# A change to a kernel

A Trainium2 kernel in raw Bass. Each change is traced through the code before it is run; then its result is given, and at the end why.

## The inputs

From the reference program:

~~~python
D_MODEL = 1024
BATCH = 1
SEQ = 256
DEPTH = 1
HEAD_DIM = 64
N_HEADS_DIL = 8
N_HEADS_MOBA = 8
N_HEADS_SELF = N_HEADS_DIL + N_HEADS_MOBA
DIL_WIDTH = N_HEADS_DIL * HEAD_DIM
MOBA_WIDTH = N_HEADS_MOBA * HEAD_DIM
MIX_WIDTH = DIL_WIDTH + MOBA_WIDTH
DILATION_PAIRS = ((128, 1), (512, 4), (2048, 16))
MOBA_BLOCK = 256
MOBA_TOPK = 3
MOBA_QCHUNK = 16
N_BUCKETS = 32
MAX_DISTANCE = 2048
N_MEM = 256
N_HEADS_MEM = 4
HEAD_DIM_MEM = D_MODEL // N_HEADS_MEM
D_FF = 2816
CONV_WIDTH = 3
EPS = 1e-6
NEG_INF = -1e30
DEPTH_2 = 2
CTX_LEN = 256
GRID_W = 64
NA_WIDTH = D_MODEL // 2
NA_HEADS = NA_WIDTH // HEAD_DIM
NA_WIN_ROWS = 8
NA_WIN_COLS = 16
NA_QCB = 16
NA_KCB = 32
RW_WIDTH = D_MODEL // 4
RW_HEADS = RW_WIDTH // HEAD_DIM
RW_DECAY_RANK = 64
RW_A_RANK = 64
RW_GATE_RANK = 128
RW_LORA = RW_DECAY_RANK + RW_A_RANK + RW_GATE_RANK
RW_IN = 3 * RW_WIDTH + 2 * RW_LORA
RW_GN_EPS = 64e-5
CV_WIDTH = D_MODEL // 4
CV_CONV_LEN = 31
MIX_WIDTH_2 = NA_WIDTH + RW_WIDTH + CV_WIDTH
def setup_inputs(seed=0):
    out = dict(first_inputs(seed))
    for name, value in second_inputs(seed + 1).items():
        if name != "x":
            out[name + "_2"] = value
    return out
def setup_inputs(seed=0):
    import zlib
    import numpy as np
    out = dict(_drawn_inputs(seed))
    spreads = {}
    factors = {'g_out_dil': 3.897,
     'g_out_moba': 4.06,
     'g_cross': 8.0,
     'g_mem': 8.0,
     'g_ffn': 3.938,
     'conv_b': 4.537,
     'norm1_g_2': 5.891,
     'norm2_g_2': 11.057,
     'na_rpb_2': 31.826,
     'rw_w2_2': 4.67,
     'rw_k_k_2': 43.776,
     'rw_k_a_2': 3.961,
     'rw_gn_g_2': 64.0,
     'rw_gn_b_2': 64.0,
     'cv_dw_b_2': 59.266,
     'cv_ln_g_2': 51.504,
     'cv_ln_b_2': 64.0,
     'final_g_2': 8.4}
    for name, (base, spread) in spreads.items():
        noise = np.random.default_rng([zlib.crc32(name.encode()), seed]).standard_normal(out[name].shape)
        drawn = base * np.exp(spread * noise) if base else spread * noise
        out[name] = jnp.asarray(drawn.astype(out[name].dtype))
    for name, factor in factors.items():
        out[name] = (out[name] * factor).astype(out[name].dtype)
    return out
~~~

## The kernel

This version passes the check below. Parts that the changes do not touch are left out, as marked.

~~~python
import math
from contextlib import ExitStack
import numpy as np
import concourse.bass as bass
from concourse import mybir
F32 = mybir.dt.float32
U32 = mybir.dt.uint32
ALU = mybir.AluOpType
ACT = mybir.ActivationFunctionType
AX_X = mybir.AxisListType.X
P = 128
SEQ = 256
# ... lines 13 to 18 left out
D_FF = 2816
# ... lines 20 to 39 left out
TILE_K = 4
CTX = slice(0, SEQ)
LAT = slice(SEQ, T2)
BOTH = slice(0, T2)
def rel_bucket_of(n):
    half = N_BUCKETS // 2
# ... lines 46 to 72 left out
        before = (row < col) if d == 0 else (row > col)
# ... lines 74 to 99 left out
    def __init__(self, sem):
        self.sem, self.base = sem, 0
    def at(self, n):
        return self.base + n
    def advance(self, n):
        self.base += n
    def part(self, n):
        mine = Counted(self.sem)
        mine.base = self.base
        self.base += n
        return mine
class Arena:
    def __init__(self, tensor, size):
        self.tensor, self.size, self.used = tensor, size, {}
# ... lines 114 to 117 left out
        at = 0
# ... lines 119 to 124 left out
        self.used[name] = (at, n)
# ... lines 126 to 133 left out
    def free(self, *names):
        for n in names:
            del self.used[n]
    def split(self, name, *parts):
        at, n = self.used.pop(name)
        for part, size in parts:
# ... lines 140 to 151 left out
    def __init__(self, pr, layer, first, n, tiles=None):
        self.pr, self.first, self.n, self.layer = pr, first, n, layer
        self.w = pr.ins["mod_w_2"][layer]
        self.tiles = pr.arena.take("mod_tiles", 2, self.HALF, GROUP) if tiles is None else tiles
        self.sums = pr.arena.take("mod_sums", n, 2, GROUP)
        self.picks = pr.arena.take("mod_picks", 2 * self.ROWS)
        self.rows = pr.arena.take("mod_rows", GROUP)
        self.full = [pr.counted(f"mod_tile{i}_full").part(16 * n) for i in range(2)]
        self.step = pr.counted("mod_sum_step").part(DT * n)
        self.picked, self.added = pr.counted("mod_picks_set").part(2), pr.counted("mod_rows_added").part(1)
# ... lines 162 to 166 left out
    def load_half(self, pool, i):
        if i < 2 * self.n:
            if i >= 2:
                pool.wait_ge(self.step.sem, self.step.at(self.HALF * (i - 1)))
            c, r = (self.first + i // 2) * GROUP, (i % 2) * self.HALF * P
            src = self.w[r:r + self.HALF * P, c:c + GROUP].rearrange("(k p) n -> p k n", p=P)
            pool.dma_start(self.tiles[:, i % 2], src).then_inc(self.full[i % 2].sem, 16)
    def set_picks(self, dve):
        nc, one = self.pr.nc, self.ROWS - 1
# ... lines 176 to 179 left out
        for half in range(2):
# ... lines 181 to 197 left out
        nc, one, n = self.pr.nc, self.ROWS - 1, 2 * self.n
# ... lines 199 to 215 left out
        nc, pr, half = self.pr.nc, self.pr, self.n // 2
# ... lines 217 to 219 left out
        src = bank.rearrange("p (j e c m) -> p e m j c", j=4, e=2, c=2)
# ... lines 221 to 228 left out
    def close(self):
        if not self.freed:
            self.free()
    def free(self):
        self.pr.arena.free("mod_tiles", "mod_sums", "mod_picks", "mod_rows")
        self.freed = True
# ... lines 235 to 239 left out
        for other in others:
# ... lines 241 to 243 left out
class Recurrence:
    LAST = 7
    SWAPPED = {1: (0, 0, 0, 0), 2: (0, 1, 0, 1), 3: (0, 1, 1, 0), 4: (0, 1, 0, 1), 5: (0, 1, 1, 0), 6: (0, 1, 0, 1)}
# ... lines 247 to 249 left out
        self.pr, self.nc = pr, pr.nc
# ... lines 251 to 254 left out
        self.A = [ar.take(f"A{i}", 8, 4, CHUNK) for i in range(2)]
# ... lines 256 to 262 left out
        self.made, self.masked, self.picked, self.seeded = c("pairs_made"), c("pairs_masked"), c("level_picked"), c("xt_seeded")
        self.xcut = c("x_cut")
        self.bkturned, self.bkmoved, self.wsum, self.wmoved = c("bk_turned"), c("bk_moved"), c("w_summed"), c("w_moved")
# ... lines 266 to 269 left out
    def close(self):
        for q, n in ((self.made, 8), (self.masked, 16), (self.picked, 24), (self.seeded, 8), (self.xcut, 4),
                     (self.bkturned, 8), (self.bkmoved, 8), (self.wsum, 4), (self.wmoved, 8), (self.xpair, 4),
                     (self.hs, 40), (self.hm, 40), (self.xs, 40), (self.xm, 40), (self.dsum, 8), (self.dmoved, 8), (self.usum, 8),
                     (self.umoved, 8), (self.ysum, 2 * (4 - self.first_out)), (self.ymoved, 2 * (4 - self.first_out)), (self.ssum, 7),
                     (self.stepped, 8), (self.carried, 7)):
            q.advance(n)
        self.pr.arena.free("state", "A0", "A1", "XTX0", "XTX1", "N", "H", "btok0", "btok1", "W0", "W1", "Dm", "U")
    def tile(self, s):
        return (s, s ^ 1)
    def chunk(self, s, d, h):
        t = self.tile(s)[d] * P + h * CHUNK
        return slice(t, t + CHUNK)
# ... lines 283 to 286 left out
    def out(self, s):
        return s >= self.first_out
# ... lines 289 to 325 left out
        made = order[0] + order[1]
# ... lines 327 to 342 left out
    def solve_pe(self, pe, s):
        if s == 4:
            return
        nc, A = self.nc, self.A[s % 2]
        B = self.pr.bank[0:4]
        kinds = 2 if self.out(s) else 1
        rows = [self.rows(h) for h in range(2)]
# ... lines 350 to 397 left out
    def solve_dve(self, dve, s):
        if s == 4:
            return
        nc, A, XT = self.nc, self.A[s % 2], self.XT[s % 2]
        B = self.pr.bank[0:4]
# ... lines 403 to 424 left out
        halves = lambda x: x.rearrange("p g (i t) -> p g i t", i=2)
# ... lines 426 to 432 left out
    def solve_act(self, act, s):
# ... lines 434 to 436 left out
        B = self.pr.bank[0:4]
# ... lines 438 to 466 left out
        nc, A, XT, N = self.nc, self.A[s % 2], self.XT[s % 2], self.N
        pairs = A[:, :, 0].rearrange("p (d h) t -> p d h t", d=2)
        rows = lambda lv: N[:, lv % 2].rearrange("p (d h) t -> p d h t", d=2)
# ... lines 470 to 489 left out
        nc, A, XT, btok = self.nc, self.A[s % 2], self.XT[s % 2], self.btok[s % 2]
        E, Y = self.pr.bank[4:6], self.pr.bank[6:8]
        tile, out, rows = self.tile(s), self.out(s), self.rows
# ... lines 493 to 546 left out
        flat = lambda x: x.rearrange("p (b i) t -> p b (i t)", b=2)
# ... lines 548 to 568 left out
        at = [2 * self.tile(s)[d] + self.half(d, c) for d in range(2)]
# ... lines 570 to 590 left out
        self.pr, self.nc, self.banks, self.before = pr, pr.nc, banks, before
        self.made = pr.counted("out_tile_made")
        self.emptied = {n: pr.counted(f"out_tile_emptied_by_{n}") for n in ("vector", "scalar")}
        self.tiles = []
        self.first = w = pr.taken
# ... lines 596 to 603 left out
        pr.taken = w
    def moved(self, t, engine):
        return self.emptied[engine].at(sum(1 for x in self.tiles[:t + 1] if x[3] == engine))
    def bank(self, t):
        return self.banks[t % len(self.banks)]
    def tensor(self, pe):
        for t, (g, w, j, _, _) in enumerate(self.tiles):
# ... lines 611 to 630 left out
    def vector(self, dve):
        yield
        for t, (_, _, _, engine, evac) in enumerate(self.tiles):
            if engine == "vector":
                dve.wait_ge(self.made.sem, self.made.at(t + 1))
                evac(dve, self.bank(t)).then_inc(self.emptied["vector"].sem, 1)
            yield
    def scalar(self, act):
        yield
        for t, (_, _, _, engine, evac) in enumerate(self.tiles):
            if engine == "scalar":
                act.wait_ge(self.made.sem, self.made.at(t + 1))
                evac(act, self.bank(t)).then_inc(self.emptied["scalar"].sem, 1)
            yield
    def close(self):
        self.made.advance(len(self.tiles))
        for name, q in self.emptied.items():
            q.advance(sum(1 for x in self.tiles if x[3] == name))
class Preparation:
    ORDER = (8, 9, 4, 5, 6, 7, 0, 1, 2, 3)
# ... lines 651 to 654 left out
        self.pr, self.nc, self.layer, self.n = pr, pr.nc, layer, n_phases
        self.B, self.lead = banks, lead
# ... lines 657 to 659 left out
        one = 2 * (SEQ + 2)
        self.pad = [kms[:, i * one:(i + 1) * one].rearrange("p (s t) -> p s t", s=2) for i in range(self.PAD)]
        self.ns, self.nt = len(seqs), T2 - seqs[0].start
        self.half = CV_LEN // 2
# ... lines 664 to 678 left out
        ar, both = self.pr.arena, range(2)
# ... lines 680 to 686 left out
        self.kk, self.sq = self.sh[:, 8:10], self.zr[0][:, :, 0]
# ... lines 688 to 692 left out
    def close(self):
        for q, n in ((self.landed, 16 * 7), (self.edged, 2), (self.cleared, 1), (self.step, 20), (self.lora, 2), (self.ranked, 2), (self.opened, 2),
                     (self.granked, 2), (self.gated, 2), (self.turned, 2), (self.vmoved, 2), (self.chain, self.chain.count), (self.exps, 2),
                     (self.ex, 2), (self.ksq, 1), (self.ksum, 2), (self.kinv, 1), (self.rooted, 1), (self.bready, 2), (self.bsum, 1),
                     (self.tap, CV_LEN), (self.cvsum, 2), (self.cvroot, 1), (self.cvdone, 1), (self.cvst, 1), (self.cvvar, 1), (self.cvinv, 1)):
            q.advance(n)
        self.pr.arena.free("sh_v", "ld1", "a0", "a1")
# ... lines 700 to 722 left out
            gates = self.pr.counted("out_tile_emptied_by_scalar")
# ... lines 724 to 739 left out
        nc, pr, sh, B = self.nc, self.pr, self.sh, self.B
        restart, w2a2, g2 = self.tables
        for _ in range(self.lead):
# ... lines 743 to 778 left out
        nc, pr, B = self.nc, self.pr, self.pr.bank[4:8]
# ... lines 780 to 799 left out
        nc, pr = self.nc, self.pr
# ... lines 801 to 813 left out
        nc, pr, sh, B = self.nc, self.pr, self.sh, self.B
        for _ in range(self.lead):
# ... lines 816 to 851 left out
        for dst, src in self.loads:
            act.dma_start(dst, src).then_inc(self.landed.sem, 16)
    def gpsimd(self, pool):
        self.nc.gpsimd.memset(self.h, 0.0).then_inc(self.cleared.sem, 1)
        for edge in (0, SEQ + 1):
            for pad in self.pad:
                last = self.nc.gpsimd.memset(pad[:, :, edge:edge + 1], 0.0)
            last.then_inc(self.edged.sem, 1)
    def vector(self, dve, lin):
        nc, pr, sh, B, layer = self.nc, self.pr, self.sh, self.B, self.layer
# ... lines 862 to 871 left out
        for _ in range(self.lead):
# ... lines 873 to 957 left out
        nc, pr, v = self.nc, self.pr, self.sh[:, 4:6]
        B, n = self.pr.bank[4:8], self.marks["bonus"]
# ... lines 960 to 979 left out
        nc, pr, layer, n = self.nc, self.pr, self.layer, self.marks["bonus"]
        half = self.nt // 2
# ... lines 982 to 999 left out
class HeadsOut:
    LATE = (4, 5)
    def __init__(self, pr, layer, y, gate, bonus, banks):
        self.pr, self.nc, self.layer, self.y, self.gate, self.bonus, self.banks = pr, pr.nc, layer, y, gate, bonus, banks
        self.t0, self.nt = (2, 2) if layer else (0, 4)
        self.n = 4 * self.nt
        self.sq, self.sums = pr.arena.take("sq", 2, self.nt * RW_WIDTH), pr.arena.take("head_sums", 2, 3, self.n)
        self.o = pr.arena.take("o", 4, self.nt * P)
        self.rows = [y[:, d, self.t0:4].rearrange("p t n -> p (t n)") for d in range(2)]
# ... lines 1009 to 1012 left out
    def free(self):
        self.pr.arena.free("sq", "head_sums", "o", "ytok", "gate0", "gate1", "ld0")
    def vector(self, dve):
        nc, sums, rows, sq, o = self.nc, self.sums, self.rows, self.sq, self.o
# ... lines 1017 to 1019 left out
        tok = slice(self.t0 * P, T2)
# ... lines 1021 to 1054 left out
    def scalar(self, act):
        nc, sums = self.nc, self.sums
# ... lines 1057 to 1066 left out
    def close(self):
        for q, k in ((self.mean, 4), (self.centred, 2), (self.squared, 2), (self.var, 6), (self.rooted, 2), (self.normed, 2),
                     (self.turned, 4), (self.gained, 4), (self.summed, 4)):
            q.advance(k)
class Linear:
    def __init__(self, pr, groups, loads=(), side=None, side_at=(), heads=None, side_banks=(0, 1), between=None, ahead=None):
        self.between, self.ahead = between or {}, ahead or {}
        self.pr, self.nc, self.groups, self.loads, self.side, self.heads = pr, pr.nc, groups, loads, side, heads
        self.side_banks = side_banks
        self.held = pr.counted("held_group_made").part(self.kept(len(groups) - 1))
        self.landed = pr.counted("next_loads_landed").part(16 * len(loads))
        self.evs = {n: pr.counted(f"banks_emptied_by_{n}").part(self.emptied(len(groups) - 1, n)) for n in ("vector", "scalar")}
        self.first = t = pr.taken
# ... lines 1080 to 1087 left out
        pr.taken = self.end = t
        self.used = pr.tile_used.part(self.end - self.first)
        pr.release += [(self.used.sem, self.used.at(i + 1)) for i in range(self.end - self.first)]
        self.sums = [[s for s, at in enumerate(side_at) if at == gi] for gi in range(len(groups))]
# ... lines 1092 to 1097 left out
    def wait_made(self, eng, gi):
        if self.groups[gi].get("held"):
            eng.wait_ge(self.held.sem, self.held.at(self.kept(gi)))
        else:
            eng.wait_ge(self.used.sem, self.used.at(self.ends[gi] - self.first))
    def wait_emptied(self, eng, gi):
        for name in self.groups[gi]["evac"]:
            eng.wait_ge(self.evs[name].sem, self.evs[name].at(self.emptied(gi, name)))
# ... lines 1106 to 1109 left out
        return fn
    def tensor(self, pe):
        nc, pr, groups, side = self.nc, self.pr, self.groups, self.side
        for gi, g in enumerate(groups):
# ... lines 1114 to 1119 stand in the diff
            if gi in self.ahead:
                self.ahead[gi](pe)
            total = g["rows"] // P
            passes = g.get("passes", (None,))
            for n_pass, tok in enumerate(passes):
                k0 = 0
                for i in range(self.start[gi], self.ends[gi]):
# ... lines 1127 to 1133 stand in the diff
                        if parts[1]:
                            self.heads.tensor(pe)
                        for n_part, ks in enumerate(parts):
                            if n_part and ks:
                                self.heads.wait_gated(pe)
                            for j in range(width // P if ks else 0):
                                for k in ks:
# ... lines 1141 to 1143 left out
                                    to = slice(0, a.shape[-1])
                                    if tok is not None:
                                        a, to = a[:, tok], tok
                                    last = nc.tensor.matmul(self.banks(gi)[j][:, to], w[:, k, j * P:(j + 1) * P], a,
                                                            start=k0 + k == 0, stop=k0 + k == final)
                    else:
                        n_tok = g["act"](0).shape[-1] // P
# ... lines 1151 to 1158 left out
                    elif n_pass == len(passes) - 1:
                        last.then_inc(self.used.sem, 1)
# ... lines 1161 to 1167 left out
                        self.between[gi, i - self.start[gi]](pe)
                    if side and gi == len(groups) - 1 and i == self.ends[gi] - 2:
                        self.wait_emptied(pe, gi - 1)
                        side.add_rows(pe, self.banks(gi + 1)[self.side_banks[0]])
# ... lines 1172 to 1178 stand in the diff
        if self.heads:
            self.heads.vector(dve)
# ... lines 1181 to 1186 stand in the diff
                side.sum_rows(dve, s)
            if side and gi == len(groups) - 1:
                side.move_rows(dve, self.banks(gi + 1)[self.side_banks[0]])
            if "vector_first" in g:
                g["vector_first"](dve)
            if "vector" in g["evac"]:
                self.wait_made(dve, gi)
                if g.get("vector_after_scalar"):
                    dve.wait_ge(self.evs["scalar"].sem, self.evs["scalar"].at(self.emptied(gi, "scalar")))
                g["evac"]["vector"](dve, self.banks(gi)).then_inc(self.evs["vector"].sem, 1)
# ... lines 1197 to 1200 left out
    def side_bank(self):
        n = self.side_banks[1]
        return self.banks(len(self.groups))[n] if n < 4 else self.pr.bank[n]
    def load(self, eng):
        for dst, src in self.loads:
            eng.dma_start(dst, src).then_inc(self.landed.sem, 16)
    def scalar(self, act):
# ... lines 1208 to 1213 stand in the diff
                norm.root_and_shift(act)
            if "scalar" in g["evac"]:
                self.wait_made(act, gi)
                if g.get("scalar_after_vector"):
                    act.wait_ge(self.evs["vector"].sem, self.evs["vector"].at(self.emptied(gi - 1, "vector")))
                g["evac"]["scalar"](act, self.banks(gi)).then_inc(self.evs["scalar"].sem, 1)
# ... lines 1220 to 1223 left out
    def close(self):
        if self.side:
            self.side.close()
        if self.heads:
# ... lines 1228 to 1233 stand in the diff
        self.x, self.h = (lambda k: pr.xT[:, k, LAT]), (lambda k: pr.hT[:, k, LAT])
        self.n = 2 if final else 1
        self.sq = pr.arena.take("entry_squares", DT, self.n, SEQ)
        self.rstd, self.mean = pr.arena.take("entry_rstd", SEQ), mean
        c = pr.counted
        self.added, self.gained, self.made = c("outputs_added"), c("rows_squared"), c("small_vectors_made")
        self.squared, self.summed, self.step, self.rooted, self.scaled, self.shifted, self.tiled = (c(x) for x in Norm.SIGNALS[1])
        if final:
            self.both = pr.smallcols(2 * DT).rearrange("p (n k) -> p n k", n=2)
    def set_gains(self, dve, norms=(0, 1)):
        nc, pr, mod, gain = self.nc, self.pr, self.mod, self.gain
# ... lines 1245 to 1249 left out
        last.then_inc(self.made.sem, 1)
        dve.wait_ge(self.made.sem, self.made.at(1))
        if self.final:
            g = pr.cols("g_final", DT)
            nc.vector.tensor_tensor(self.both[:, 0], g, gain[:, 0, :, 0], ALU.mult).then_inc(self.made.sem, 1)
            nc.vector.tensor_tensor(self.both[:, 1], g, g, ALU.mult).then_inc(self.made.sem, 1)
            dve.wait_ge(self.made.sem, self.made.at(3))
    def wait_added(self, eng, k):
# ... lines 1258 to 1260 left out
        elif k < 7:
            eng.wait_ge(self.added.sem, self.added.at(k - 3))
        else:
            d.wait_emptied(eng, len(d.groups) - 1)
    def square(self, act):
        for k in range(DT):
            self.wait_added(act, k)
            self.nc.scalar.activation(self.sq[:, k, 0], self.x(k), ACT.Square).then_inc(self.squared.sem, 1)
# ... lines 1269 to 1285 left out
    def taken(self, pe):
# ... lines 1287 to 1318 left out
    def close(self):
        for q, n in ((self.added, 3), (self.squared, DT), (self.gained, DT * (self.n - 1)), (self.summed, 1), (self.step, 4 if self.final else 2),
                     (self.rooted, self.n), (self.scaled, DT), (self.shifted, DT), (self.made, 3 if self.final else 1), (self.tiled, DT - 1)):
            q.advance(n)
class SevenProducts:
    ORDER = ("11", "22", "12", "21")
    SUMS = ("11", "u", "t", "22", "u3", "12", "21")
    LAST_READ = {"2": "11", "5": "t", "6": "u", "7": "u3", "3": "12", "4": "21"}
    def __init__(self, pr, lin, norms, hidden, side, early_sums, late_sums):
        self.pr, self.nc, self.lin, self.norms, self.hidden, self.side = pr, pr.nc, lin, norms, hidden, side
        self.t, self.u = pr.arena.take("sum165", 2 * SEQ), pr.arena.take("sum16", 2 * SEQ)
        self.p1 = [pr.arena.take(f"product1_{i}", 2 * SEQ) for i in range(2)]
        self.raw = [pr.arena.take(f"up{q}", 2 * SEQ) for q in range(4)]
        self.rows = dict(T1=norms[1].sq[:, 4:8], T2=norms[1].sq[:, 0:4], T3=self.B(0, LAT), T4=norms[0].sq[:, 0:4])
        self.first = norms[0].sq[:, 4:8]
        c = pr.counted
        self.made, self.emptied, self.copied = c("out_tile_made"), c("out_tile_emptied_by_vector"), c("out_tile_emptied_by_scalar")
        self.wsum, self.tready = c("w_summed"), c("tokens_ready")
# ... lines 1337 to 1350 left out
    def number(self, g, p):
        return self.made.at(self.sequence.index((g, p)) + 1)
    def out(self, g, what):
        return self.emptied.at(self.sums.index((g, what)) + 1)
    def bank(self, g, p):
        return self.banks[self.sequence.index((g, p)) % 7]
    def width(self, g):
        return self.pr.weights[self.base + 2 * g][2] // 2
    def A(self, g, row, col):
        w, half = self.pr.slot(self.base + 2 * g + col), self.width(g)
        return w[:, :, row * half:(row + 1) * half]
    def B(self, row, tok):
        return self.pr.hT[:, 4 * row:4 * row + 4, tok]
# ... lines 1364 to 1417 left out
    def weight_sums(self, dve, g):
        nc = self.nc
        for i in range(2):
            self.pr.wait_tile(dve, self.base + 2 * g + i)
        if g:
            dve.wait_ge(self.made.sem, self.number(g - 1, "5"))
        first = self.first[:, :, 0:self.width(g)]
        nc.vector.tensor_tensor(first, self.A(g, 1, 0), self.A(g, 1, 1), ALU.add).then_inc(self.wsum.sem, 1)
        nc.vector.tensor_tensor(self.A(g, 1, 0), self.A(g, 0, 0), self.A(g, 1, 0), ALU.subtract).then_inc(self.wsum.sem, 1)
    def weight_sums_in_place(self, dve, g):
        nc, first = self.nc, self.first[:, :, 0:self.width(g)]
        dve.wait_ge(self.made.sem, self.number(g, "1"))
        dve.wait_ge(self.wsum.sem, self.wsum.at(4 * g + 1))
        nc.vector.tensor_tensor(self.A(g, 0, 0), first, self.A(g, 0, 0), ALU.subtract).then_inc(self.wsum.sem, 1)
        dve.wait_ge(self.made.sem, self.number(g, "2"))
        dve.wait_ge(self.wsum.sem, self.wsum.at(4 * g + 3))
        nc.vector.tensor_tensor(self.A(g, 0, 1), self.A(g, 0, 1), self.A(g, 0, 0), ALU.subtract).then_inc(self.wsum.sem, 1)
# ... lines 1435 to 1444 left out
    def vector(self, dve):
# ... lines 1446 to 1452 left out
        def put(g, q, one, other):
# ... lines 1454 to 1456 left out
            dst = per_tile(self.raw[i], g) if g % 2 else self.quarter(g, q)
# ... lines 1458 to 1508 left out
    def copy_first(self, act, g):
        n = 2 * self.width(g)
        act.wait_ge(self.made.sem, self.number(g, "1"))
        if g >= 2:
            act.wait_ge(self.emptied.sem, self.out(g - 2, "u"))
        self.nc.scalar.activation(self.p1[g % 2][:, 0:n], self.bank(g, "1")[:, 0:n], ACT.Copy).then_inc(self.copied.sem, 1)
# ... lines 1515 to 1533 left out
    def close(self):
        self.side.close()
        self.norms[1].close()
        for q, n in ((self.made, 7 * self.n), (self.emptied, 7 * self.n), (self.copied, self.n), (self.wsum, 4 * self.n), (self.tready, 4),
# ... lines 1538 to 1543 stand in the diff
    def __init__(self, pr, n, src, dst, gain, tokens, n_tiles=DT, shift=None, made_by=None, place=0, bank=0, after=None):
        self.pr, self.nc, self.slot, self.src, self.dst, self.gain, self.shift = pr, pr.nc, n + 2 * bool(after), src, dst, gain, shift
        self.tokens, self.n_tiles, self.made_by, self.place, self.bank = tokens, n_tiles, made_by, place, bank
        c = pr.counted
        self.squared, self.summed, self.chain, self.rooted, self.scaled, self.shifted, self.tiled = (
            c(x).part(k) for x, k in zip(self.SIGNALS[n], (n_tiles, 1, 2, 1, n_tiles, n_tiles if shift else 0, n_tiles - 1)))
        self.sq = pr.arena.take(f"norm{self.slot}_squares", n_tiles, tokens)
        self.rstd = pr.arena.take(f"norm{self.slot}_rstd", tokens)
        self.freed = False
    def square(self, act, arrived):
        for k in range(self.n_tiles):
            arrived(act, k)
            self.nc.scalar.activation(self.sq[:, k], self.src(k), ACT.Square).then_inc(self.squared.sem, 1)
    def add_tiles(self, dve):
        for k in range(1, self.n_tiles):
# ... lines 1559 to 1561 left out
            self.nc.vector.tensor_tensor(self.sq[:, 0], self.sq[:, 0], self.sq[:, k], ALU.add).then_inc(self.tiled.sem, 1)
    def add_up(self, pe, bank):
        pe.wait_ge(self.tiled.sem, self.at(self.tiled, self.n_tiles - 1))
        self.nc.tensor.matmul(bank[:, 0:self.tokens], self.pr.tab("ones"), self.sq[:, 0], start=True, stop=True).then_inc(self.summed.sem, 1)
    def taken(self, pe):
# ... lines 1567 to 1588 left out
    def close(self):
        if not self.freed:
            self.free()
    def free(self):
        self.pr.arena.free(f"norm{self.slot}_squares", f"norm{self.slot}_rstd")
        self.freed = True
    def at(self, q, n):
        return q.at(n)
class MixedHeads:
    def __init__(self, norms):
        self.norms = norms
# ... lines 1600 to 1602 left out
class ExpertTiles:
    def __init__(self, pr):
# ... lines 1605 to 1612 left out
        own = [pr.arena.take(f"own_slot{i}", 4 * GROUP) for i in range(n_own)]
# ... lines 1614 to 1619 left out
    def source(self, j, e):
        wg, wu, wd = (self.ins[f"moe_w_{n}_2"][0] for n in ("gate", "up", "down"))
        if j < self.n_in:
            part, k = divmod(j, DT)
# ... lines 1624 to 1628 left out
    def place(self, j):
        slot = self.slots[j % EXPERT_SLOTS]
# ... lines 1631 to 1641 left out
    def __init__(self, pr, layer, early):
        self.pr, self.nc, self.layer, self.early = pr, pr.nc, layer, early
        self.seen = []
        self.shaped, self.windowed = pr.counted("window_landed"), pr.counted("bias_windowed")
        self.cleared = pr.counted("unbiased_cleared") if layer else pr.renamed("unbiased_cleared", "x_normed")
        self.landed = [pr.counted(f"side_load{n}_landed") for n in range(4)]
    def take(self, end):
        ar = self.pr.arena
        if end and not self.seen:
            self.unbiased, self.shape = ar.take("unbiased", SEQ), ar.take("window", GRID_W)
        for n in range(len(self.seen), end):
            self.seen.append(ar.take(f"bias{n}", 2, ROWS_APART * GRID_W))
            assert ar.used["unbiased"][0] < ar.used[f"bias{n}"][0]
# ... lines 1655 to 1665 left out
    def close(self):
        self.shaped.advance(16)
        self.windowed.advance(4)
        for q in self.landed:
            q.advance(64)
        self.cleared.advance(0 if self.early else 1)
# ... lines 1672 to 1728 left out
    def free(self):
        self.pr.arena.free("vector_rows", "gain_rows", "token_rows", "diag", "squares", "buckets", "rel_bias", "lines", "zero")
# ... lines 1731 to 1866 left out
    def close(self):
        for q, n in ((self.cleared, 3), (self.consts, 16), (self.xin, 32), (self.gin, 16), (self.vin, 16 * len(self.places[0::2])),
                     (self.vin_odd, 16 * len(self.places[1::2])), (self.win, 32), (self.bin_, 32), (self.raw, 4), (self.rawm, 4), (self.normed, 4),
                     (self.vturned, 1), (self.gturned, 1), (self.gmoved, 5), (self.made, 2), (self.linem, 2), (self.wturned, 8), (self.wmoved, 8),
                     (self.squared, 2), (self.chain, 2), (self.rooted, 3), (self.diagm, 2), (self.vmoved, 1), (self.kstep, 1), (self.stored, 32),
                     (self.zstored, 16), (self.rstored, 16)):
            q.advance(n)
class Stage:
    def __init__(self, tensor, vector, scalar, moved, n, buffers):
        self.tensor, self.vector, self.scalar, self.moved, self.n, self.buffers = tensor, vector, scalar, moved, n, buffers
    def wait_moved(self, eng):
        eng.wait_ge(self.moved.sem, self.moved.at(self.n))
class Program:
# ... lines 1880 to 1898 left out
    def sb(self, name, shape, dt=F32):
        return self.ctx.enter_context(self.nc.sbuf_tensor(name, shape, dt))
# ... lines 1901 to 1934 left out
    def slot(self, i):
        return self.ring[:, i % WEIGHT_SLOTS]
    def wait_tile(self, pe, i):
        pe.wait_ge(self.slot_full[i % WEIGHT_SLOTS].sem, 16 * (i // WEIGHT_SLOTS + 1))
# ... lines 1939 to 1962 left out
    def head_attention(self, pairs, bias_in=None):
# ... lines 1964 to 1973 left out
        S, PT, O = self.bank[0:4], self.bank[4:6], self.bank[6:8]
# ... lines 1975 to 2100 left out
    def attention(self, units, before):
# ... lines 2102 to 2112 left out
        PT = self.bank[3:6]
        O = self.bank[6:8]
# ... lines 2115 to 2252 left out
    def block_one(self):
# ... lines 2254 to 2329 left out
        hidden = ar.take("hidden", D_FF // P, SEQ)
# ... lines 2331 to 2362 left out
        parts = [slice(i * P, (i + 1) * P) for i in range(2)]
        own = [slice(SEQ + i * P, SEQ + (i + 1) * P) for i in range(2)]
# ... lines 2365 to 2367 left out
        groups = [F(D, h, {"vector": self.residual(0, LAT)}), F(D, rows[0], {"vector": self.residual(1, own[0])}, held=True),
                  F(D, rows[1], {"vector": self.residual(1, own[1])}, again=True, beside=[norms[0]])]
        for j0 in range(0, D_FF // P, 4):
            n = min(4, D_FF // P - j0)
            halves = dict(passes=parts, needs=norms, beside=[norms[1]]) if j0 == 0 else {}
# ... lines 2373 to 2416 left out
                heads.wait_moved(act)
                second.scalar(act)
                recall.scalar(act)
                third.scalar(act)
# ... lines 2421 to 2427 stand in the diff
        levels = ar.take("levels", 6, 2, CHUNK)
        eye = ar.take("eye", CHUNK)
        restart = ar.take("restart", T2)
        w2a2 = ar.take("w2a2", 2, RW_WIDTH)
# ... lines 2432 to 2468 left out
    def block_two(self, down):
        nc, ins, ar = self.nc, self.ins, self.arena
        xT, hT = self.xT, self.hT
        at = lambda a: (lambda j: a[:, j])
        mean = self.smallcols(SEQ)
        for layer in range(2):
            ctx = layer == 0
            seqs = [CTX, LAT] if ctx else [LAT]
            own = BOTH if ctx else LAT
            mod = self.mod[layer]
# ... lines 2479 to 2487 stand in the diff
            lead = 4
# ... lines 2489 to 2494 stand in the diff
            if side:
                side.free()
            def add_up(pe, side=side, entry=entry):
# ... lines 2498 to 2503 stand in the diff
            prep.take_products()
            n_own = own.stop - own.start
            h_all = lambda k: hT[:, k, :]
            h_own = lambda k: hT[:, k, own]
            h_ctx, h_lat = (lambda k: hT[:, k, CTX]), (lambda k: hT[:, k, LAT])
# ... lines 2509 to 2518 left out
            lin = Projection(self, lin_banks, [
# ... lines 2520 to 2528 left out
                {0: lambda pe: last.wait_emptied(pe, len(down) - 2), 1: add_up, 3: entry.taken})
# ... lines 2530 to 2567 left out
            pairs = []
# ... lines 2569 to 2594 left out
            def gates(n, mod=mod):
# ... lines 2596 to 2599 left out
            F = lambda rows, act, evac, **kw: dict(kind="F", rows=rows, act=act, evac=evac, **kw)
            step = n_own // 2
            parts = [slice(own.start + i * step, own.start + (i + 1) * step) for i in range(2)]
# ... lines 2603 to 2610 left out
            groups = [F(D, mixed, {"vector": self.residual(0, own, gates(0))}),
                      F(D, mixed_part(0), {"vector": self.residual(1, parts[0], gated(0))}, held=True),
                      F(D, mixed_part(1), {"vector": self.residual(1, parts[1], gated(1))}, again=True, beside=[norms[0]])]
            if layer == 0:
                hidden = ar.take("hidden", D_FF // P, T2)
# ... lines 2616 to 2634 left out
                        out_product.scalar(act)
                        seven.scalar(act)
                out_product.close()
                seven.close()
# ... lines 2639 to 2645 stand in the diff
                ar.free("cvout")
                self.experts(tiles, gates(1)[0][1], norms[1], final_gain, *route_tables)
    def route_loads(self):
        ar, ins = self.arena, self.ins
# ... lines 2650 to 2654 left out
    def experts(self, tiles, gate_column, norm, final_gain, router, earlier, iota, items):
        nc, ar, ins = self.nc, self.arena, self.ins
        hT, xT = self.hT, self.xT
        E, I = N_EXPERTS, MAX_ITEMS
        A, R = TOKEN_TILES, ROWS32
# ... lines 2660 to 2666 left out
        number = ar.take("number", 16).bitcast(I32)
# ... lines 2668 to 2670 left out
        gates, kept, old = ar.take("gates", 4), ar.take("kept", 4), ar.take("old", 4).bitcast(I32)
# ... lines 2672 to 2691 left out
        y_dram = nc.dram_tensor("expert_rows", ((I - 1) * ITEM_TOKENS, D), F32, kind="Internal")
# ... lines 2693 to 2706 left out
        scattered, added = c("outputs_scattered"), c("outputs_added")
        stored, squared, chain, rooted = c("output_stored"), c("squared"), c("rstd_step"), c("rooted")
        LG, TOP, IX, E1, DL, DN, M0, M1, MS, PM, PB = 0, 8, 16, 24, 27, 28, 32, 40, 48, 64, 72
        widths, n_in, down, per, full, slots = tiles.widths, tiles.n_in, tiles.down, tiles.per, tiles.full, tiles.slots
# ... lines 2711 to 2713 left out
        used = self.tile_used
# ... lines 2715 to 3172 left out
def kernel(**inputs):
# ... lines 3174 to 3177 left out
    for name in _NAMES:
        a = np.ascontiguousarray(inputs[name])
        arrays[f"in_{name}"] = a
        ins[name] = nc.dram_tensor(f"in_{name}", a.shape, mybir.dt.from_np(a.dtype), kind="ExternalInput").ap()
    tables = np.concatenate(list(_TABLES.values()), axis=1)
    arrays["shape_tables"] = tables
    ins["tables"] = nc.dram_tensor("shape_tables", tables.shape, F32, kind="ExternalInput").ap()
# ... lines 3185 to 3187 left out
~~~

## The check

Each version is built for the chip and then run in the instruction-level simulator with its race detector on. The run must end, and the outputs must be finite and agree with the reference within bounds. A version can fail by a data race, a semaphore race, a deadlock, NaN or inf, wrong values, a read of memory that it has not written, or a refusal by the build. The simulator fills memory that was never written with NaN and refuses most reads of bytes that still belong to an earlier tile.

## Change 1, to the kernel above

~~~diff
--- before.py
+++ after.py
@@ -1114,6 +1114,8 @@
             beside = g.get("beside", ())
             if gi >= 2:
                 self.wait_emptied(pe, gi - 2)
+            if gi == 1 and groups[0]["kind"] == "S":
+                groups[0]["product"].wait_emptied(pe)
             if gi >= 1:
                 for norm in groups[gi - 1].get("beside", ()):
                     norm.taken(pe)
@@ -1127,7 +1129,9 @@
                     _, nk, width = pr.weights[i]
                     pr.wait_tile(pe, i)
                     w = pr.slot(i)
-                    if g["kind"] == "F":
+                    if g["kind"] == "S":
+                        last = g["product"].chunk(pe, i - self.start[gi])
+                    elif g["kind"] == "F":
                         late = self.heads.LATE if self.heads and gi == 0 else ()
                         final = late[-1] if late else total - 1
                         parts = [[k for k in range(nk) if k0 + k not in late], [k for k in range(nk) if k0 + k in late]]
@@ -1172,7 +1176,9 @@
         if side:
             side.turn_rows(pe, self.side_bank())
     def gpsimd(self, pool):
-        if self.side:
+        if self.groups[0]["kind"] == "S":
+            self.groups[0]["product"].gpsimd(pool, self)
+        elif self.side:
             self.side.load(pool)
     def vector(self, dve):
         side, groups = self.side, self.groups
@@ -1181,6 +1187,9 @@
         if side:
             side.set_picks(dve)
         for gi, g in enumerate(groups):
+            if g["kind"] == "S":
+                g["product"].vector(dve, self).then_inc(self.evs["vector"].sem, 1)
+                continue
             for norm in g.get("beside", ()):
                 norm.root_and_scale(dve, self.banks(gi + 1)[norm.bank])
             for s in self.sums[gi]:
@@ -1208,6 +1217,9 @@
         if self.heads:
             self.heads.scalar(act)
         for gi, g in enumerate(self.groups):
+            if g["kind"] == "S":
+                g["product"].scalar(act)
+                continue
             for norm in g.get("beside", ()):
                 norm.square(act, self.arrived(norm))
             for norm in g.get("beside", ()):
@@ -1228,6 +1240,8 @@
             self.heads.close()
         for norm in [x for g in self.groups for x in g.get("beside", ())]:
             norm.close()
+        if self.groups[0]["kind"] == "S":
+            self.groups[0]["product"].close()
 class Entry:
     def __init__(self, pr, layer, mod, gain, down, bank, mean, final):
         self.pr, self.nc, self.layer, self.mod, self.gain, self.down, self.bank, self.final = pr, pr.nc, layer, mod, gain, down, bank, final
@@ -1538,6 +1552,166 @@
                      (self.silu, 2 * self.n), (self.times, 2 * self.n)):
             q.advance(n)
         self.pr.arena.free("sum165", "sum16", "product1_0", "product1_1", *(f"up{q}" for q in range(4)))
+class SevenDown:
+    ORDER = ("1", "2", "5", "6", "7", "3", "4")
+    SIGNALLED = ORDER[:-1]
+    SUMS = ("11", "u", "t", "11 put", "22", "u3", "22 put", "12", "21", "12 put")
+    BANK = {"1": 4, "2": 5, "5": 6, "6": 0, "7": 1, "3": 2, "4": 3}
+    def __init__(self, pr, hidden, toks, rows, gates):
+        self.pr, self.nc, self.hidden, self.toks, self.rows, self.gates = pr, pr.nc, hidden, toks, rows, gates
+        self.n_tok = toks[0].stop - toks[0].start
+        self.base = pr.taken
+        self.n = -(-D_FF // (TILE_K * P))
+        n = 2 * self.n_tok
+        self.first = pr.arena.take("down_sum", 2, SEQ)
+        self.last_out = pr.arena.take("down_out", n)
+        c = pr.counted
+        self.made, self.copied, self.added = c("out_tile_made"), c("out_tile_emptied_by_scalar"), c("out_tile_emptied_by_vector")
+        self.wsum, self.tsum = c("w_summed"), c("tokens_ready")
+    def share(self, squares):
+        n = 2 * self.n_tok
+        flat = squares.rearrange("p k n t -> p (k n t)")
+        self.p1, self.u, self.t, out = (flat[:, i * n:(i + 1) * n] for i in range(4))
+        self.c = [out, self.last_out]
+    def pairs(self, c):
+        return min(TILE_K, D_FF // P - TILE_K * c) // 2
+    def number(self, c, p):
+        return self.made.at(len(self.SIGNALLED) * c + self.SIGNALLED.index(p) + 1)
+    def out(self, what):
+        return self.added.at(self.SUMS.index(what) + 1)
+    def A(self, c, out, k):
+        return self.pr.slot(self.base + c)[:, k:2 * self.pairs(c):2, out * SEQ:(out + 1) * SEQ]
+    def S1(self, c):
+        return self.first[:, 0:self.pairs(c)]
+    def B(self, c, k, tok):
+        a = TILE_K * c
+        return self.hidden[:, a + k:a + 2 * self.pairs(c):2, self.toks[tok]]
+    def T(self, c, i):
+        flat = self.pr.hT[:, 4 * (c % 2) + i - 1, 0:self.pairs(c) * self.n_tok]
+        return flat.rearrange("p (k t) -> p k t", t=self.n_tok)
+    def bank(self, p):
+        return self.pr.bank[self.BANK[p]]
+    def product(self, pe, c, p, a, b):
+        n = self.n_tok
+        for j in range(2):
+            for k in range(self.pairs(c)):
+                last = self.nc.tensor.matmul(self.bank(p)[:, j * n:(j + 1) * n], a[:, k, j * P:(j + 1) * P], b[:, k],
+                                             start=c == 0 and k == 0 and j == 0, stop=c == self.n - 1 and k == self.pairs(c) - 1 and j == 1)
+        if p in self.SIGNALLED:
+            last.then_inc(self.made.sem, 1)
+        return last
+    def chunk(self, pe, c):
+        self.product(pe, c, "1", self.A(c, 0, 0), self.B(c, 0, 0))
+        self.product(pe, c, "2", self.A(c, 0, 1), self.B(c, 1, 0))
+        pe.wait_ge(self.wsum.sem, self.wsum.at(4 * c + 1))
+        pe.wait_ge(self.tsum.sem, self.tsum.at(4 * c + 1))
+        self.product(pe, c, "5", self.S1(c), self.T(c, 1))
+        pe.wait_ge(self.wsum.sem, self.wsum.at(4 * c + 3))
+        pe.wait_ge(self.tsum.sem, self.tsum.at(4 * c + 2))
+        self.product(pe, c, "6", self.A(c, 0, 0), self.T(c, 2))
+        pe.wait_ge(self.tsum.sem, self.tsum.at(4 * c + 3))
+        self.product(pe, c, "7", self.A(c, 1, 0), self.T(c, 3))
+        pe.wait_ge(self.wsum.sem, self.wsum.at(4 * c + 4))
+        self.product(pe, c, "3", self.A(c, 0, 1), self.B(c, 1, 1))
+        pe.wait_ge(self.tsum.sem, self.tsum.at(4 * c + 4))
+        return self.product(pe, c, "4", self.A(c, 1, 1), self.T(c, 4))
+    def wait_emptied(self, pe):
+        pe.wait_ge(self.copied.sem, self.copied.at(1))
+        pe.wait_ge(self.added.sem, self.out("t"))
+    def weight_sums(self, dve, c):
+        nc = self.nc
+        self.pr.wait_tile(dve, self.base + c)
+        if c:
+            dve.wait_ge(self.made.sem, self.number(c - 1, "5"))
+        nc.vector.tensor_tensor(self.S1(c), self.A(c, 1, 0), self.A(c, 1, 1), ALU.add).then_inc(self.wsum.sem, 1)
+        nc.vector.tensor_tensor(self.A(c, 1, 0), self.A(c, 0, 0), self.A(c, 1, 0), ALU.subtract).then_inc(self.wsum.sem, 1)
+    def weight_sums_in_place(self, dve, c):
+        nc = self.nc
+        dve.wait_ge(self.made.sem, self.number(c, "1"))
+        dve.wait_ge(self.wsum.sem, self.wsum.at(4 * c + 1))
+        nc.vector.tensor_tensor(self.A(c, 0, 0), self.S1(c), self.A(c, 0, 0), ALU.subtract).then_inc(self.wsum.sem, 1)
+        dve.wait_ge(self.made.sem, self.number(c, "2"))
+        dve.wait_ge(self.wsum.sem, self.wsum.at(4 * c + 3))
+        nc.vector.tensor_tensor(self.A(c, 0, 1), self.A(c, 0, 1), self.A(c, 0, 0), ALU.subtract).then_inc(self.wsum.sem, 1)
+    def token_sums(self, pool, lin, c):
+        nc = self.nc
+        if c >= 2:
+            pool.wait_ge(lin.used.sem, lin.used.at(c - 1))
+        b11, b12, b21, b22 = self.B(c, 0, 0), self.B(c, 0, 1), self.B(c, 1, 0), self.B(c, 1, 1)
+        nc.gpsimd.tensor_tensor(self.T(c, 1), b12, b11, ALU.subtract).then_inc(self.tsum.sem, 1)
+        pool.wait_ge(self.tsum.sem, self.tsum.at(4 * c + 1))
+        nc.gpsimd.tensor_tensor(self.T(c, 2), b22, self.T(c, 1), ALU.subtract).then_inc(self.tsum.sem, 1)
+        nc.gpsimd.tensor_tensor(self.T(c, 3), b22, b12, ALU.subtract).then_inc(self.tsum.sem, 1)
+        pool.wait_ge(self.tsum.sem, self.tsum.at(4 * c + 2))
+        nc.gpsimd.tensor_tensor(self.T(c, 4), b21, self.T(c, 2), ALU.subtract).then_inc(self.tsum.sem, 1)
+    def gpsimd(self, pool, lin):
+        side, halves = lin.side, 2 * len(lin.sums[0])
+        if side:
+            side.load_half(pool, 0)
+            side.load_half(pool, 1)
+        self.token_sums(pool, lin, 0)
+        self.token_sums(pool, lin, 1)
+        for c in range(2, self.n):
+            if side and c - 2 < halves:
+                side.load_half(pool, c)
+            self.token_sums(pool, lin, c)
+        if side:
+            for i in range(2 + min(halves, self.n - 2), 2 * side.n):
+                side.load_half(pool, i)
+    def add_out(self, dve, i, tile, tok):
+        nc, n, x = self.nc, self.n_tok, self.pr.xT
+        for j in range(2):
+            src, dst = self.c[i][:, j * n:(j + 1) * n], x[:, tile + j, self.rows[tok]]
+            if self.gates:
+                last = nc.vector.scalar_tensor_tensor(dst, src, self.gates[tok](tile + j), dst, ALU.mult, ALU.add)
+            else:
+                last = nc.vector.tensor_tensor(dst, src, dst, ALU.add)
+        return last
+    def vector(self, dve, lin):
+        nc, side = self.nc, lin.side
+        halves = [(s, half) for s in lin.sums[0] for half in range(2)]
+        self.weight_sums(dve, 0)
+        for c in range(self.n):
+            self.weight_sums_in_place(dve, c)
+            if c + 1 < self.n:
+                self.weight_sums(dve, c + 1)
+            for s, half in halves[c:c + 1]:
+                side.sum_half(dve, s, half)
+        n, end = 2 * self.n_tok, self.n - 1
+        product = lambda p: self.bank(p)[:, 0:n]
+        add = lambda to, one, other: nc.vector.tensor_tensor(to, one, other, ALU.add).then_inc(self.added.sem, 1)
+        dve.wait_ge(self.copied.sem, self.copied.at(1))
+        dve.wait_ge(self.made.sem, self.number(end, "2"))
+        add(self.c[0], product("2"), self.p1)
+        dve.wait_ge(self.made.sem, self.number(end, "6"))
+        add(self.u, product("6"), self.p1)
+        dve.wait_ge(self.added.sem, self.out("u"))
+        add(self.t, product("5"), self.u)
+        self.add_out(dve, 0, 0, 0).then_inc(self.added.sem, 1)
+        dve.wait_ge(self.made.sem, self.number(end, "7"))
+        dve.wait_ge(self.added.sem, self.out("t"))
+        add(self.c[1], product("7"), self.t)
+        add(self.u, product("7"), self.u)
+        dve.wait_ge(self.added.sem, self.out("22"))
+        self.add_out(dve, 1, 2, 1).then_inc(self.added.sem, 1)
+        dve.wait_ge(self.made.sem, self.number(end, "3"))
+        dve.wait_ge(self.added.sem, self.out("11 put"))
+        add(self.c[0], product("3"), self.t)
+        dve.wait_ge(self.added.sem, self.out("22 put"))
+        dve.wait_ge(lin.used.sem, lin.used.at(self.n))
+        add(self.c[1], product("4"), self.u)
+        dve.wait_ge(self.added.sem, self.out("12"))
+        self.add_out(dve, 0, 0, 1).then_inc(self.added.sem, 1)
+        dve.wait_ge(self.added.sem, self.out("21"))
+        return self.add_out(dve, 1, 2, 0)
+    def scalar(self, act):
+        act.wait_ge(self.made.sem, self.number(self.n - 1, "1"))
+        self.nc.scalar.activation(self.p1, self.bank("1")[:, 0:2 * self.n_tok], ACT.Copy).then_inc(self.copied.sem, 1)
+    def free(self):
+        self.pr.arena.free("down_sum", "down_out")
+    def close(self):
+        for q, n in ((self.made, len(self.SIGNALLED) * self.n), (self.copied, 1), (self.added, len(self.SUMS)), (self.wsum, 4 * self.n), (self.tsum, 4 * self.n)):
+            q.advance(n)
 class Norm:
     SIGNALS = [("squared", "squares_summed", "mean_ready", "rooted", "scaled", "shifted", "squares_added"),
                ("next_squared", "next_squares_summed", "next_mean_ready", "next_rooted", "next_scaled", "next_shifted", "next_squares_added")]
@@ -2421,7 +2595,8 @@
         opened.close()
         conv.advance(n_conv)
         added = self.counted("outputs_added")
-        return [F(D_FF, at(hidden), {"vector": self.residual(0, LAT)}), F(D_FF, at(hidden), {"vector": self.residual(1, LAT, added=added)})]
+        return [dict(kind="S", rows=D_FF, hidden=hidden, toks=parts, out_rows=own, gates=None, evac=("vector",)),
+                F(D_FF, at(hidden), {"vector": self.residual(1, LAT, added=added)})]
     def rwkv_loads(self, layer):
         ar, ins = self.arena, self.ins
         causal = ar.take("causal", 2, 2 * CHUNK)
@@ -2479,9 +2654,11 @@
             gain = self.smallcols(32).rearrange("p (n k c) -> p n k c", n=2, c=2)
             ctx_norm = Norm(self, 0, lambda k: xT[:, k, CTX], lambda k: hT[:, k, CTX], lambda k: gain[:, 0, k, 1:2], SEQ,
                             shift=lambda k: mod[:, k, 1:2], made_by=None if ctx else (0, 1), place=1)
-            down[-2 if ctx else -1]["beside"] = [ctx_norm]
+            down[-1]["beside"] = [ctx_norm]
             side = None if ctx else SideProduct(self, 1, 6, 6)
-            last = Linear(self, down, side=side, side_at=() if ctx else (0,) * 6, side_banks=(2, 1))
+            g = down[0]
+            halved = g["product"] = SevenDown(self, g["hidden"], g["toks"], g["out_rows"], g["gates"])
+            last = Linear(self, down, side=side, side_at=() if ctx else (0, 0, 0, 1, 1, 1), side_banks=(2, 1))
             bias_in = NeighbourBias(self, layer, 0 if ctx else 2)
             lin_banks, prep_banks = (self.bank[0:4], self.bank[4:8]) if ctx else (self.bank[4:8], self.bank[0:4])
             rw_tables, rw_loads = self.rwkv_loads(layer)
@@ -2489,6 +2666,7 @@
             prep = Preparation(self, layer, 24, prep_banks, seqs, lead)
             prep.tables, prep.loads = rw_tables[0:3], rw_loads
             entry = Entry(self, layer, mod, gain, last, lin_banks[3], mean, ctx)
+            halved.share(entry.sq)
             down[-1]["vector_first"] = lambda dve: entry.add_tiles(dve, range(4))
             down[-1]["vector_then"] = lambda dve: entry.add_tiles(dve, range(4, DT))
             ctx_norm.free()
@@ -2498,6 +2676,7 @@
                 if side:
                     side.wait_finished(pe)
                 entry.add_up(pe)
+            halved.free()
             ar.free("hidden", "entry_squares", "entry_rstd")
             qk = ar.take("qk", 8, T2)
             v = ar.take("v", 4, 512)
@@ -2639,7 +2818,8 @@
                 ar.free("cvout")
                 both = gates(1)
                 half = [lambda k, t=t: hidden[:, k, t] for t in (CTX, LAT)]
-                down = [F(D_FF, at(hidden), {"vector": self.residual(0, BOTH, both)}), F(D_FF, half[0], {"vector": self.residual(1, CTX, both[0:1])}),
+                down = [dict(kind="S", rows=D_FF, hidden=hidden, toks=(CTX, LAT), out_rows=(CTX, LAT), gates=[column for _, column in both], evac=("vector",)),
+                        F(D_FF, half[0], {"vector": self.residual(1, CTX, both[0:1])}),
                         F(D_FF, half[1], {"vector": self.residual(1, LAT, both[1:2], self.counted("outputs_added"))})]
             else:
                 self.linear(groups, loads=[(final_gain, bass.AP(ins["final_g_2"].tensor, 0, [[0, P], [1, D]]))] + loads, heads=out, then=tiles.load_first)
~~~

### Trace

1. Hunks in order.
- `Linear.tensor`: an extra PE wait before group 1; kind "S" tiles go to `chunk`.
- `gpsimd`, `vector`, `scalar`, `close` of `Linear`: kind "S" is handed to the product.
- `SevenDown`: seven banks (4, 5, 6, 0, 1, 2, 3); arena names `down_sum`, `down_out`; semaphores `out_tile_made`, `out_tile_emptied_by_scalar`, `out_tile_emptied_by_vector`, `w_summed`, `tokens_ready`; scratch in `hT` and `entry.sq`.
- Group 0 of both `down` lists becomes an "S" dict.
- `ctx_norm` always sits beside `down[-1]`; `side_at` becomes `(0, 0, 0, 1, 1, 1)`.
- `halved.share` and `halved.free` are added.

2. Algebra. `A(c, out, k)` is a block of out half × k parity. S1 = A21+A22, `A(1,0)` = A11−A21, `A(0,0)` = S1−A11, `A(0,1)` = A12−S2. Tokens: T1 = b12−b11, T2 = b22−T1, T3 = b22−b12, T4 = b21−T2. Then c11 = P2+P1, u = P6+P1, t = P5+u, c22 = P7+t, u3 = P7+u, c12 = P3+t, c21 = P4+u3. T4's sign is turned, so adding P4 is right. `add_out` puts c11 at tiles 0–1 of tok 0, c22 at tiles 2–3 of tok 1, c12 at tiles 0–1 of tok 1 and c21 at tiles 2–3 of tok 0. This is Winograd's form.

3. Shapes. D_FF/P = 22, so n = 6 chunks; c = 0..4 have 2 pairs, c = 5 has 1. At c = 5, `B` for k = 1 is `hidden[:, 21:22:2]` and `A` for k = 1 is `1:2:2`, one tile each. T with n_tok = 256 spans 512 columns, the width T2; with 128, it spans 256. Rows 4·(c%2)+i−1 run 0..7. All are in bounds.

4. PSUM flags. Both j halves share a bank; 2·256 fp32 is exactly 2 KiB. Does the j = 1 half lack a start? `start=c == 0 and k == 0 and j == 0` clears the bits of the whole bank; per the Trainium skill's PSUM page, a later matmul without the flag overwrites where the bit is clear, and the columns are disjoint. The first j = 1 matmul therefore overwrites, and later chunks accumulate.

5. Weight sums. DVE order: sums(0), in place(0), sums(1), in place(1) and so on, giving `wsum` 4c+1..4c+4 in order. Chunk 0: product 5 needs 1, product 6 needs 3 (covering `A(1,0)` at 2 for product 7), product 3 needs 4. The overwrite of `A(0,0)` waits for `number(c, "1")`, that of `A(0,1)` for `"2"`. S1 of c+1 waits for `number(c, "5")`; its DVE reader is covered by the DVE's own wait for `wsum` 4c+3. The slot is released by `used` on product 4, after PE has seen `wsum` 4c+4, so no DVE access remains. `"4"` is not in `SIGNALLED`, so its last matmul carries only the `used` increment.

6. Token sums on GpSimd. All operands are SBUF fp32. c = 2 waits for `used.at(1)`, chunk 0 done, before rewriting rows 0–3; c = 5 waits for `used.at(4)`, chunks 0–3. The reads of T1 and T2 sit behind waits at 4c+1 and 4c+2. The first trip has no wait for the writers of `hidden` or the old readers of `hT`. PE's product 1 reads `hidden` with no printed wait either, and the old group 0 likewise carried no `needs`; what separates the stages is in lines left out. This remains a residual risk.

7. Deadlock with the side loads. Pool at c = 2 waits for half 0's sum, which DVE reaches after `weight_sums(1)`, needing only product 5 of chunk 0 and so tokens of chunk 0. At c = 5 Pool waits for half 3, after `weight_sums(4)`, needing product 5 of chunk 3, whose tokens were issued at Pool's c = 3. The rest, halves 6..11, follow; half 6 waits for half 4, summed at DVE's c = 4. Sums 3..5 run in group 1. There is no cycle.

8. Final sums. Counts: 11=1, u=2, t=3, 11 put=4, 22=5, u3=6, 22 put=7, 12=8, 21=9, 12 put=10; emission order matches, ten in all. Every read has its wait: t on 2, c22 on 3, `c[0]` rewritten on 4, `c[1]` rewritten on 7 (which covers u3). P4 waits for `used.at(6)`. Each add has one PSUM input. The returned `add_out` carries the `evs["vector"]` increment.

9. Banks against the next groups. If groups alternate between 0:4 and 4:8, group 1 needs 4, 5 and 6: `copied.at(1)` frees 4 and `out("t")` = 3 covers 5 and 6; bank 7 is unused. Group 2 waits for group 0's emptied count, after which 0..3 are read.

10. `entry.sq` scratch. Layer 1: four regions of 512 fill 8·1·256 = 2048 exactly; layer 0 uses 1024 of 4096. Could ACT's squares overwrite it early? `square` calls `wait_added` first; its branch for k < 4 is left out, but those tiles are just what group 0 produces, and its signal comes after the last read.

11. `ctx_norm` moves to group 1 in layer 0. Its `hT` writes come after DVE has left the S group, which waited for `used.at(6)`, so T is dead. PE no longer meets `norm.taken` inside `down` there; layer 1 already had the norm on the last group. The consuming wait in the projection is in lines left out.

12. Semaphore names. `Preparation` also takes `out_tile_emptied_by_scalar` under the name `gates`, in lines mostly left out. Does it count on it while `copied` is unadvanced? Its printed `close` does not advance such a counter; the rest is not shown.

13. New arena names: 2 KiB plus at most 2 KiB per partition, freed before `qk` is taken. `qk` and `v` are filled from `lin`, after `down` on PE and DVE. The arena total cannot be formed.

14. Forecast. No printed line yields a fault. The riskiest new access is the rewrite of `hT` rows by GpSimd, closed from c = 2 by `pool.wait_ge(lin.used.sem, lin.used.at(c - 1))`. The residue is a first-trip ordering or shared-counter slip in unseen lines. A pass is expected.

Verdict before the run: it passes the check (chance of passing: 66 in 100).

### Result

The version failed with a data race.

~~~text
RaceCondition: Single-core race (core 0)
WRITE(weight_ring) without proper synchronization with prior op READ(weight_ring) which is PE instruction #1445, but this WRITE is only synchronized with PE instructions through #1444. The current op is SDMA packets on HWDGE queue of SP (qSPDynamicHW) engines 0,1,2,3,4,5,6,7,8,9,10,11,12,13,14,15 (#89 on engine 0).
Prior Instruction I-3956 :  PE Matmult wait:S[shifted]>=1 out=[dt.float32@bank_set:[[4096, 128], [1, 256]]] in=[dt.float32@normed_set:[[4096, 128], [1, 256]], dt.float32@weight_ring_set:[[8192, 128], [1, 128]]] start_tensor_calc=True stop_tensor_calc=False tile_size=(128, 128) tile_position=(0, 0) 
Current Instruction I-4555 :  SP DMACopy wait:S[out_tile_made]>=4 out=[dt.float32@weight_ring_set:[[8192, 128], [512, 4], [1, 256]]] in=[dt.float32@in_w_in_2_set+2560:[[3328, 128], [425984, 4], [1, 256]]] queue=qSPDynamicHW mode=Copy oob_is_err=True cce_op=AluOpType.bypass single_packet=False ant_dge_precooked=True  update:S[slot0_full]+=16
~~~

## Trying a fix

The SP load of a `w_in_2` tile overwrites a `weight_ring` slot on `out_tile_made` >= 4, while PE #1445, the matmul that waits for `shifted` >= 1, still reads it; the load is ordered only after PE #1444. `Projection` is likely the class whose `made` is `out_tile_made`, with release counts fixed at construction. `SevenDown` takes the same counter unreserved and advances it only in `close`. Built beside it, the projection counts from the same base. Chunk 0's products "1", "2", "5", "6" already reach 4, and `down` gives 6 * 6 = 36. Change 1's `self.made, self.copied, self.added = ...` sets this off. The counts must be reserved before `Projection` is built, as `Linear` does with `part`. Closing earlier would move `SevenDown`'s own waits. The scalar, vector, `w_summed` and `tokens_ready` counters have the same slip.

~~~diff
--- before.py
+++ after.py
@@ -1241,6 +1241,4 @@
         for norm in [x for g in self.groups for x in g.get("beside", ())]:
             norm.close()
-        if self.groups[0]["kind"] == "S":
-            self.groups[0]["product"].close()
 class Entry:
     def __init__(self, pr, layer, mod, gain, down, bank, mean, final):
@@ -1567,6 +1565,8 @@
         self.last_out = pr.arena.take("down_out", n)
         c = pr.counted
-        self.made, self.copied, self.added = c("out_tile_made"), c("out_tile_emptied_by_scalar"), c("out_tile_emptied_by_vector")
-        self.wsum, self.tsum = c("w_summed"), c("tokens_ready")
+        self.made = c("out_tile_made").part(len(self.SIGNALLED) * self.n)
+        self.copied = c("out_tile_emptied_by_scalar").part(1)
+        self.added = c("out_tile_emptied_by_vector").part(len(self.SUMS))
+        self.wsum, self.tsum = c("w_summed").part(4 * self.n), c("tokens_ready").part(4 * self.n)
     def share(self, squares):
         n = 2 * self.n_tok
@@ -1710,7 +1710,4 @@
     def free(self):
         self.pr.arena.free("down_sum", "down_out")
-    def close(self):
-        for q, n in ((self.made, len(self.SIGNALLED) * self.n), (self.copied, 1), (self.added, len(self.SUMS)), (self.wsum, 4 * self.n), (self.tsum, 4 * self.n)):
-            q.advance(n)
 class Norm:
     SIGNALS = [("squared", "squares_summed", "mean_ready", "rooted", "scaled", "shifted", "squares_added"),
~~~

The projection's counter now starts 36 higher, so this release becomes 40 and cannot pass on products of `down`. The reserved counts 36, 1, 10, 24 and 24 equal the increments issued, and dropping `close` avoids counting them twice. A stage built earlier but still open would see its base move; the printed closes speak against that. A second fault may still be hidden, in the norm moved to the last group or in unseen users of `out_tile_emptied_by_scalar`. Chance of passing: 77 in 100.

The patched version passed the check.

The pass confirms that reserving the counts removes the race. It does not test each of the five counters alone, and the patched version was not run on a chip. The other four counters lacked the same reservation, but nothing printed shows a user of `w_summed` or `tokens_ready` that was numbered too early. The patch cures the fault: it corrects the numbers, adds no wait, and gives up no part of the change. Naming `Projection` as the class that takes `out_tile_made`, and saying that it fixes its release counts at construction, were guesses at left-out lines. The message itself shows the wait for 4.

## Why change 1 failed

A stage's increments must be counted into the shared base before a later stage computes its numbers on the same semaphore. The rule comes from the code, where `at` returns `self.base + n` at the moment of the call. Before the change the `down` groups were kind F, and their matmuls raised `used` and not `out_tile_made`, so the next stage read a right base.

On a chip the kernel could compute with wrong weights: the Trainium skill's architecture page says engines synchronize only through semaphores, so the DMA can replace weights before or during the read. That damage was not run.

The trace in hindsight. Step 12 fell short, though what it says of the printed lines holds. It asked whether `Preparation` counts "while `copied` is unadvanced", then leaned on "Its printed `close` does not advance such a counter". What matters is whether another user fixes its numbers before `SevenDown.close`. The step looked only at `out_tile_emptied_by_scalar`, and no step asked the same of `out_tile_made`.

Step 8 counted the ten vector increments correctly, but only relative to the product's own base. The printed code pointed further. `Linear` reserves with `.part(...)` and then fills `pr.release` with `self.used.at(i + 1)`, so numbers are fixed at construction. Another printed class takes `pr.counted("out_tile_made")`, `out_tile_emptied_by_{n}` and `pr.taken` in its constructor. `block_two` builds its next stage with callbacks into `last`, so the two lifetimes overlap.

Step 14 left a "shared-counter slip in unseen lines" as residue but still forecast a pass. Its "No printed line yields a fault" was false, since the unreserved `c("out_tile_made")` is printed in the diff. Its choice of the `hT` rewrite as the riskiest access pointed away from the fault.

To carry over. When a new stage increments semaphores that are shared by name and numbered at build time, check that its count is reserved before the next stage's constructor computes waits or slot releases on them, not merely advanced at a later `close`.
